# A change to a kernel

A Trainium2 kernel in raw Bass. Each change is traced through the code before it is run; then its result is given, and at the end why.

## The inputs

From the reference program:

~~~python
D_MODEL = 1024
BATCH = 1
SEQ = 128
DEPTH = 2
DEC_BATCH = 1
DEC_SEQ = 256
PAST_LEN = 128
GRID_W = 64
HEAD_DIM = 64
A_HEADS = 6
A_WIDTH = A_HEADS * HEAD_DIM
LORA_W = 64
LORA_A = 64
LORA_G = 128
N_DIR = 2
DECAY_SCALE = 0.606531
B_Q_HEADS = 6
B_KV_HEADS = 2
B_WIDTH = B_Q_HEADS * HEAD_DIM
KV_WIDTH = B_KV_HEADS * HEAD_DIM
ROPE_THETA = 10000.0
Q_BLOCK = 128
POOL_WINDOWS = (2, 4, 8, 16)
C_GROUPS = 4
C_GROUP_W = 64
C_WIDTH = C_GROUPS * C_GROUP_W
MIX_WIDTH = A_WIDTH + B_WIDTH + C_WIDTH
IN_SPLITS = (A_WIDTH, A_WIDTH, A_WIDTH, N_DIR * LORA_W, N_DIR * LORA_A, LORA_G,
             B_WIDTH, KV_WIDTH, KV_WIDTH, C_WIDTH)
IN_COLS = sum(IN_SPLITS)
N_GROUPS = 4
EXP_PER_GROUP = 4
N_EXPERTS = N_GROUPS * EXP_PER_GROUP
TOP_K_INNER = 2
D_EXPERT = 256
ALPHA = (2 * DEPTH) ** 0.25
BETA = (8 * DEPTH) ** -0.25
LN_EPS = 1e-5
GN_EPS = 64e-5
QK_EPS = 1e-6
kernel_name = "hybrid_rwkv7_gqa_pool_hmoe_diffusion_step"
F32 = jnp.float32
~~~

The reference program's inputs, by name, type and shape:

~~~text
x_prompt: float32 [1, 128, 1024]
x_sample: float32 [1, 256, 1024]
state_rwkv: float32 [1, 2, 2, 6, 64, 64]
cache_k: float32 [1, 2, 128, 2, 64]
cache_v: float32 [1, 2, 128, 2, 64]
c: float32 [1, 1024]
c_ctx: float32 [1024]
w_in: float32 [2, 1024, 2432]
w_out: float32 [2, 1024, 1024]
w_mod: float32 [2, 1024, 6144]
b_mod: float32 [2, 6144]
ln1_g: float32 [2, 1024]
ln1_b: float32 [2, 1024]
ln2_g: float32 [2, 1024]
ln2_b: float32 [2, 1024]
rw_w0: float32 [2, 2, 384]
rw_w2: float32 [2, 2, 64, 384]
rw_a0: float32 [2, 2, 384]
rw_a2: float32 [2, 2, 64, 384]
rw_g2: float32 [2, 128, 384]
rw_kk: float32 [2, 384]
rw_ka: float32 [2, 384]
rw_rk: float32 [2, 6, 64]
rw_gn_g: float32 [2, 384]
rw_gn_b: float32 [2, 384]
q_norm: float32 [2, 64]
k_norm: float32 [2, 64]
pool_w: float32 [2, 4, 64, 64]
pool_scale: float32 [2, 256]
rt_grp_w: float32 [2, 1024, 4]
rt_grp_b: float32 [2, 4]
rt_exp_w: float32 [2, 1024, 16]
rt_exp_b: float32 [2, 16]
moe_w1: float32 [2, 16, 1024, 256]
moe_w3: float32 [2, 16, 1024, 256]
moe_w2: float32 [2, 16, 256, 1024]
~~~

## The kernel

This version passes the check below. Parts that the changes do not touch are left out, as marked.

~~~python
from contextlib import ExitStack
import numpy as np
import concourse.bass as bass
from concourse import mybir
ALU = mybir.AluOpType
ACT = mybir.ActivationFunctionType
AX = mybir.AxisListType
F32 = mybir.dt.float32
U8 = mybir.dt.uint8
BF16 = mybir.dt.bfloat16
P = 128
DEPTH = 2
# ... lines 13 to 15 left out
T = SEQ + DEC
NT = T // P
GRID_W = 64
HD = 64
AH = 6
NJ = AH // 2
KVH = 2
GRP = 3
# ... lines 24 to 31 left out
LEVELS = 6
C = 64
# ... lines 34 to 57 left out
ORDER = [("mod", 0, i) for i in range(MOD_FIRST)]
# ... lines 59 to 72 left out
    slot_of, prev_of, last, turn, over = [], [], [-1] * (RING + EXTRA), 0, 0
    for n, (kind, _, _) in enumerate(ORDER):
        if kind in ("mod", "in", "out"):
            slot, turn = min(range(RING), key=lambda i: last[i] + USED_LATE.get(ORDER[last[i]], 0) if last[i] >= 0 else i - RING), 0
        elif kind in ("over13", "over2"):
# ... lines 78 to 82 left out
        last[slot] = n
# ... lines 84 to 92 left out
    kind, _, i = item
# ... lines 94 to 108 left out
def constants():
    f = np.float32
    ident = np.eye(P, dtype=f)
# ... lines 112 to 129 left out
        tt = np.arange(length)
# ... lines 131 to 138 left out
    s, tt = np.arange(P)[:, None], np.arange(P)[None, :]
# ... lines 140 to 144 left out
        same = s2 // (2 * b) == t2 // (2 * b)
# ... lines 146 to 148 left out
    before = np.stack([s2 < t2, s2 > t2], 1).astype(f)
    upto = np.stack([s2 <= t2, s2 >= t2], 1).astype(f)
    half_masks = np.stack([upto, upto, before], 2)
    half_ident = np.tile(np.eye(C, dtype=f), (2, 1))
# ... lines 153 to 159 left out
def build(nc, a, out):
    y_prompt, y_sample, new_state, new_k, new_v = out
    with ExitStack() as ctx:
        def sb(name, shape, dt=F32):
            return ctx.enter_context(nc.sbuf_tensor(name, shape, dt))
        def sem(name):
            return ctx.enter_context(nc.semaphore(name))
        psum = ctx.enter_context(nc.psum_tensor("bank", [P, 8, 512], F32))
        bank = [psum[:, i, :] for i in range(8)]
        n_mats = a["mats"].shape[1]
        cst = sb("cst", [P, n_mats])
        at = [0]
# ... lines 172 to 174 left out
        ident, head_ones, rot = const(P), const(P), const(P)
# ... lines 176 to 179 left out
        half_masks = const(2 * 3 * C).rearrange("p (d m n) -> p d m n", d=2, m=3)
        half_ident = const(C)
        token = const(NT)
        lev = sb("lev", [P, LEVELS, 4, C], U8)
# ... lines 184 to 191 left out
        mixed = u
# ... lines 193 to 200 left out
        plan = sb("plan", [1, 1 + OVERS], mybir.dt.int32)
        row_in = sb("row_in", [P, PASSES], mybir.dt.int32)
        row_out = sb("row_out", [P, PASSES], mybir.dt.int32)
        u_rows = nc.dram_tensor("u_rows", [T, D], F32).ap()
# ... lines 205 to 212 stand in the diff
        route_b = sb("route_b", [1, 20])
        ctx_k = sb("ctx_k", [P, P])
        ctx_v = sb("ctx_v", [P, P])
        state_nat = sb("state_nat", [P, NJ, P])
# ... lines 217 to 219 left out
        def view(*shape):
            n = int(np.prod(shape))
            v = region[:, off[0]:off[0] + n]
            off[0] += n
            assert off[0] <= REGION, off[0]
            if len(shape) == 2:
                v = v.rearrange("p (a b) -> p a b", a=shape[0])
            if len(shape) == 3:
                v = v.rearrange("p (a b c) -> p a b c", a=shape[0], b=shape[1])
            return v
        r_t = view(NJ, T)
        kk_t = view(NJ, T)
        v_t = view(NJ, T)
        kd_t = view(2, NJ, T)
        b_t = view(2, NJ, T)
# ... lines 235 to 239 left out
        y_tok = y_t.rearrange("p j n -> p (j n)").rearrange("p (t n) -> p t n", t=NT)
# ... lines 241 to 246 left out
        xx_m = view(NJ, 4, C)
        at_m = view(NJ, 4, C)
        ut_m = view(NJ, 2 * 4, C)
        be_kd = view(2, NJ, 2 * P)
        r_al = view(2 * 2, NJ, 2 * P)
        tok_m = view(2, NJ, 2 * P)
# ... lines 253 to 259 stand in the diff
        s_sum = view(NJ, 2, C)
# ... lines 261 to 324 left out
        rows = view(DEPTH, P)
# ... lines 326 to 343 left out
        tok_mm, a_mm, t_mm, x_mm, msc_mm, lv_mm = (sem("tok_mm"), sem("a_mm"), sem("t_mm"), sem("x_mm"),
                                                   sem("msc_mm"), sem("lv_mm"))
        ry_mm, sa_mm, st_mm, yo_mm = sem("ry_mm"), sem("sa_mm"), sem("st_mm"), sem("yo_mm")
# ... lines 347 to 352 left out
        over_mm, un_mm = sem("over_mm"), sem("un_mm")
# ... lines 354 to 360 stand in the diff
        g1_in, n1_in, g2_in, n2_in = sem("g1_in"), sem("n1_in"), sem("g2_in"), sem("n2_in")
# ... lines 362 to 372 left out
        scaled_up, at_up, x_up, si_up = sem("scaled_up"), sem("at_up"), sem("x_up"), sem("si_up")
        msc_up, rs_up, s_up, y_up = sem("msc_up"), sem("rs_up"), sem("s_up"), sem("y_up")
# ... lines 375 to 381 left out
        x_init = sem("x_init")
        def tiles(s):
            return ((0, 0), (1, 2), (2, 1))[s]
        def tc(t):
            return slice(t * P, (t + 1) * P)
# ... lines 387 to 407 left out
        def rows64(p):
            return slice(p * C, (p + 1) * C)
        def parity(hh, d):
            return hh if d == 0 else 1 - hh
        def chunk(n, d):
            s, hh = divmod(n, 2)
            return 2 * tiles(s)[d] + parity(hh, d)
        def step(l, n, j):
            return NJ * (6 * l + n) + j + 1
        def inner_step(l, n, j):
            return NJ * (5 * l + n - 1) + j + 1
        def lev_step(l, s, k, j):
# ... lines 420 to 425 stand in the diff
            kind, l, i = ORDER[n]
            if kind == "mod":
                return mod_mm, N_MOD * l + i + 1
            if kind == "in":
# ... lines 430 to 447 left out
        def row(eng, at_row, n, src, cols=P, to=0, done=None):
# ... lines 449 to 452 left out
        def _(sp):
            def item(n, first_expert=None):
                kind, l, i = ORDER[n]
# ... lines 456 to 467 left out
                def halves(dst, src):
# ... lines 469 to 474 left out
                elif kind == "in" and i == 2:
# ... lines 476 to 478 left out
                    for hq in range(GRP * KVH):
                        to = P * (hq % GRP) + HD * (hq // GRP)
# ... lines 481 to 544 left out
        def _(pool):
# ... lines 546 to 578 left out
            for l in range(DEPTH):
# ... lines 580 to 588 left out
                if l == 0:
                    pool.wait_ge(score_mm, 1)
                    pool.dma_start(y_rows.rearrange("(a p) n -> a p n", p=P),
# ... lines 592 to 602 stand in the diff
                                       g_sb.rearrange("p (k n) -> p k n", k=4)).then_inc(g_out, 16)
                pool.wait_ge(so_cp, l + 1)
# ... lines 605 to 608 left out
                pool.wait_ge(exp_up, 6 * (3 * l + 3))
                pool.wait_ge(g_out, 16 * (l + 1))
                pool.dma_start(rows_a, g_rows[0:2].unsqueeze(0).broadcast_to([P, 2, D])).then_inc(g1_in, 16)
                pool.wait_ge(proj_mm, NT * HALVES * l + 1)
                for k, name in enumerate(("ln1_g", "ln1_b")):
                    pool.dma_start(rows_b[:, k, :], a[name][l:l + 1].broadcast_to([P, D])).then_inc(n1_in, 16)
# ... lines 615 to 657 left out
        def _(pe):
# ... lines 659 to 662 left out
            def attention(l):
                def scores(u):
# ... lines 665 to 672 left out
                    for to, keys, at in spans:
                        for g in range(KVH):
                            rows = slice(g * HD, (g + 1) * HD)
# ... lines 676 to 725 left out
            def pooling_out(l):
                for c in range(2):
                    pe.wait_ge(pool_cp, 2 * l + c + 1)
                    for g in range(2):
                        rows_g = slice(g * HD, (g + 1) * HD)
                        last = pe.matmul(pool_bank(c)[rows_g, 0:T], pool_w[rows_g, c, :], pool_d[rows_g, c, :],
                                         start=True, stop=True)
                    last.then_inc(poolw_mm, 1)
# ... lines 734 to 755 stand in the diff
                        last = pe.transpose(bank[6][:, tc(j)], state_nat[:, j, :], ident)
                    last.then_inc(si_mm, 1)
# ... lines 758 to 773 stand in the diff
                        pe.wait_ge(scaled_up, 2 * n + 2)
                        pe.wait_ge(tok_cp, 4 * (n + 1))
                    else:
                        pe.wait_ge(msc_up, NJ * n + j)
                    for d in range(2):
                        for e in range(2):
                            for p in range(2):
                                pe.matmul(bank[6 + e][rows64(p), 3 * d * C:(3 * d + 1) * C],
                                          of(2, j, d, p)[rows64(e)], of(0, j, d, p)[rows64(e)], start=True, stop=True)
                        for e in range(2):
                            for p in range(2):
                                last = pe.matmul(bank[6 + e][rows64(p), (3 * d + 1) * C:(3 * d + 3) * C].rearrange("p (m n) -> p m n", m=2),
# ... lines 786 to 810 stand in the diff
                    pe.wait_ge(t_cp, lev_step(l, s, k, j))
# ... lines 812 to 818 left out
                for k in range(1, LEVELS):
                    first_product(k, 0)
                    if k > 1:
                        second_product(k - 1, NJ - 1)
# ... lines 823 to 828 stand in the diff
                    if 2 <= k < 2 + NJ:
                        masked(k - 2)
                second_product(LEVELS - 1, NJ - 1)
# ... lines 832 to 851 stand in the diff
                        if sub == 2:
                            pe.wait_ge(si_up, l + 1)
# ... lines 854 to 861 stand in the diff
                                    last = pe.matmul(bank[2 * j + e][rows64(parity(hh, d)), m * C:(m + 1) * C],
                                                     of(1 - m, j, d, parity(hh, d))[rows64(e)], s_t[rows64(e), j, d, :],
                                                     start=True, stop=True)
                        last.then_inc(ry_mm, 1)
# ... lines 866 to 872 stand in the diff
                            pe.wait_ge(x_up, lev_step(l, s, LEVELS - 1, j))
# ... lines 874 to 882 stand in the diff
                        if sub < 5:
                            for m in range(2):
                                for d in range(2):
                                    for e in range(2):
                                        rows = rows64(parity(hh, d))
                                        of_e = slice(j * P + e * C, j * P + (e + 1) * C)
                                        rhs = v_tok[rows, tiles(s)[d], of_e] if m == 0 else sa_s[rows, j, e * C:(e + 1) * C]
# ... lines 890 to 907 stand in the diff
# ... lines 908 to 921 left out
            def mod_turn(l, i, lo=0, dst=bank[7]):
# ... lines 923 to 926 left out
                pe.transpose(dst[:, lo:lo + P], mod_row[:, :], ident).then_inc(modt_mm, 1)
# ... lines 928 to 951 left out
            for l in range(DEPTH):
# ... lines 953 to 1105 left out
                    rwkv_step(l, s)
# ... lines 1107 to 1112 stand in the diff
                    w = item_in("out", l, half).rearrange("p (c n) -> p c n", c=KT)
                    for c in cs:
                        last = pe.matmul(proj_bank(t, half)[:, :], mixed[:, c, tc(t)], w[:, c, :], start=(c == NJ),
# ... lines 1116 to 1118 left out
                pe.wait_ge(y_up, step(l, 5, NJ - 1))
# ... lines 1120 to 1128 left out
                def project_tile(t, half):
                    project(t, half, ([] if t == 0 else others) + list(range(NJ))).then_inc(proj_mm, 1)
# ... lines 1131 to 1138 left out
                def token_rows(t):
                    for half in range(HALVES):
                        for q in range(4):
                            last = pe.transpose(bank[2 * t + half][:, tc(q)], u[:, 4 * half + q, tc(t)], ident)
                        last.then_inc(utok_mm, 1)
                for half in range(HALVES):
                    project_tile(0, half)
                for half in range(HALVES):
# ... lines 1147 to 1158 stand in the diff
                keep_running(bank[6], 3)
# ... lines 1160 to 1184 left out
                def hidden(p):
                    n = ROUNDS * l + p
                    of = {}
# ... lines 1188 to 1205 left out
                def down(p):
                    n = ROUNDS * l + p
                    of = {}
# ... lines 1209 to 1299 left out
        def _(act):
            def copy(dst, src):
                return act.activation(dst, src, ACT.Copy)
# ... lines 1303 to 1416 left out
            def attention(l):
                def width(u):
                    return P if u < GRP else T
                def exps(u):
                    act.wait_ge(max_up, NP * l + u + 1)
                    if u >= 2:
                        act.wait_ge(pt_mm, NP * l + u - 1)
                    for g in range(KVH):
                        act.activation(prob[u % 2][:, g, 0:width(u)], bank[score_bank(u) + g][:, 0:width(u)], ACT.Exp,
                                       bias=stat[:, 0, 2 * u + g:2 * u + g + 1], scale=HD ** -0.5,
                                       accum_out=stat[:, 1, 2 * u + g:2 * u + g + 1]).then_inc(prob_up, 1)
                def turned(u):
# ... lines 1429 to 1431 left out
                    for g in range(KVH):
                        copy(prob_t[u % 2][:, g, 0:width(u)], bank[6 + g][:, 0:width(u)]).then_inc(pt_cp, 1)
# ... lines 1434 to 1444 left out
                for c in range(2):
                    act.wait_ge(pool_mm, 2 * l + c + 1)
# ... lines 1447 to 1453 stand in the diff
                    with_t, sign = (((1, -1), (0, -1), (1, 1)), ((0, 1), (1, 1), (0, -1)))[d][kind]
                    act.activation(dst[:, :, tc(d)].rearrange("p j (c n) -> p j c n", c=2), runs[:, :, :, with_t:with_t + C], ACT.Exp,
                                   scale=sign * DECAY).then_inc(exp_up, 1)
# ... lines 1457 to 1460 left out
            def group_square(l, t):
                act.wait_ge(gn_c, NT * l + t + 1)
                act.activation(gn_q[:, t, :], y_tok[:, t, :], ACT.Square).then_inc(gn_sq, 1)
            def rwkv_step(l, s):
# ... lines 1465 to 1468 left out
                if s == 1:
# ... lines 1470 to 1472 left out
                    copy(state_out[:, :, :].rearrange("p j n -> p (j n)"), bank[7][:, 0:T]).then_inc(so_cp, 1)
                def tok(g):
                    w = 4 if g % 2 == 0 else 2
# ... lines 1476 to 1483 stand in the diff
                        if l + 1 < DEPTH and j == 1 and k >= 2:
                            mod_turned(l + 1, 4 * s + k - 2, 2 * P, bank[3])
# ... lines 1486 to 1506 stand in the diff
                for hh in range(2):
                    for j in range(NJ):
                        act.wait_ge(sa_mm, step(l, 2 * s + hh, j))
                        copy(sa_s[:, j, :], bank[2 * j][:, 4 * C:6 * C]).then_inc(sa_cp, 1)
# ... lines 1511 to 1522 left out
            for l in range(DEPTH):
                front(l)
                attention(l)
                for c in range(2):
                    act.wait_ge(poolw_mm, 2 * l + c + 1)
                    act.activation(mixed[:, 2 * NJ + c, :], pool_bank(c)[:, 0:T], ACT.Copy,
                                   scale=par[:, l, PSC + c:PSC + c + 1]).then_inc(poolw_cp, 1)
                act.wait_ge(gt_mm, l + 1)
                copy(g_sb, bank[4][0:KT, :]).then_inc(gt_cp, 1)
                act.wait_ge(rates_up, 2 * NJ * (l + 1))
                act.activation(edge, centre, ACT.Exp, scale=-DECAY).then_inc(edge_up, 1)
# ... lines 1534 to 1622 left out
        def _(dve):
            steps = [0]
            def mark(ins):
                steps[0] += 1
                ins.then_inc(vec_step, 1)
                return steps[0]
            def after(n=None):
                dve.wait_ge(vec_step, steps[0] if n is None else n)
            def link(ins):
                mark(ins)
                after()
# ... lines 1634 to 1746 left out
            def decays(l, d, j):
# ... lines 1748 to 1756 left out
                tt(run[:, lo:lo + NC, :], run[:, lo:lo + NC, :],
                   centre[:, lo:lo + NC].unsqueeze(2).broadcast_to([P, NC, C + 1]), ALU.subtract).then_inc(rates_up, 1)
# ... lines 1759 to 1767 left out
            def attention(l):
                def maxima(u):
                    w = P if u < GRP else T
                    at = slice(2 * u, 2 * u + 2)
# ... lines 1772 to 1774 left out
                    ts(stat[:, 0, at], stat[:, 2, at], HD ** -0.5, None, ALU.mult).then_inc(max_up, 1)
                def normal(u):
                    w = P if u < GRP else T
                    at = slice(2 * u, 2 * u + 2)
# ... lines 1779 to 1784 left out
                for u in range(NP + 1):
                    if u < NP:
# ... lines 1787 to 1807 stand in the diff
                c0, c1 = chunk(n, 0), chunk(n, 1) - 1
                return pairs[:, 5 * j + c0:15 + 5 * j + c1 + 1:15 + c1 - c0]
            def wide_pair(v):
                return v.unsqueeze(2).broadcast_to([P, 2, C])
            def group_norm_mean(l, t):
                y = y_tok[:, t, :].rearrange("p (h n) -> p h n", h=AH)
                link(dve.tensor_reduce(gn_mu[:, t, :], y, AX.X, ALU.add))
                stt(y, gn_mu[:, t, :].unsqueeze(2).broadcast_to([P, AH, HD]), -1.0 / HD, y, ALU.mult, ALU.add).then_inc(gn_c, 1)
# ... lines 1816 to 1819 left out
            def group_norm_scale(l, t):
# ... lines 1821 to 1823 left out
                tt(y, y, gn_var[:, t, :].unsqueeze(2).broadcast_to([P, AH, HD]), ALU.mult).then_inc(gn_up, 1)
# ... lines 1825 to 1840 stand in the diff
                    link(tt(pairs.rearrange("p (i c) -> p i c", c=NC - 1), edges[:, :, 0:NC - 1], edges[:, :, 1:NC], ALU.mult))
                if s == 1:
# ... lines 1843 to 1846 left out
                    last.then_inc(si_up, 1)
                for k in range(1, LEVELS):
                    if 3 <= k < 3 + NJ:
                        unmask(l, s, k - 3)
                    if s == 1 and k == 2:
                        dve.wait_ge(y_up, step(l, 1, NJ - 1))
# ... lines 1853 to 1916 stand in the diff
                for t in range(1, NT):
# ... lines 1918 to 1927 left out
                for j in range(NJ):
                    after(first_step + j + 1)
                    dve.wait_ge(g_mm, NJ * l + j + 1)
                    tt(mixed[:, j, :], y_f[:, j, :], bank[3 + j][:, 0:T], ALU.mult).then_inc(mixa_up, 1)
# ... lines 1932 to 2185 left out
~~~

## The check

Each version is built for the chip and then run in the instruction-level simulator with its race detector on. The run must end, and the outputs must be finite and agree with the reference within bounds. A version can fail by a data race, a semaphore race, a deadlock, NaN or inf, wrong values, a read of memory that it has not written, or a refusal by the build. The simulator fills memory that was never written with NaN and refuses most reads of bytes that still belong to an earlier tile. The race detector takes semaphore waits and drains, with what follows from them, as order. Queue order serves between TensorE's matmuls and transposes, except in the row-tile case below; on another engine it does not order a compute instruction's write after an earlier compute instruction's read, whatever the distance. It also counts as data races, when nothing orders them, two engines on one PSUM bank and 32-partition quadrant, reads included; two matmuls from different row tiles of one tiling mode into one bank and quadrant; and two Pool instructions in which different Q7 cores both read or both write the same 16 partitions, the cores being counted from each operand's start partition. A wait on an engine's compute instruction covers its earlier compute instructions. Most reads of SBUF or PSUM bytes last written under another tensor's name are refused, padding included.

## Change 1, to the kernel above

~~~diff
--- before.py
+++ after.py
@@ -205,8 +205,9 @@
         y_rows = nc.dram_tensor("y_rows", [2 * T, D], F32).ap()
         g_rows = nc.dram_tensor("g_rows", [4, D], F32).ap()
         one_less_ka = sb("one_less_ka", [P, NJ])
-        lora_w2 = sb("lora_w2", [P, NJ * P])
-        lora_a2 = sb("lora_a2", [P, NJ * P])
+        lora_wa = sb("lora_wa", [P, 2 * NJ * P])
+        lora_w2, lora_a2 = lora_wa[:, 0:NJ * P], lora_wa[:, NJ * P:2 * NJ * P]
+        xx_b = lora_wa[:, :].rearrange("p (j q n) -> p j q n", j=NJ, q=4)
         lora_g2 = sb("lora_g2", [P, NJ * P])
         pool_w = sb("pool_w", [P, 2, HD])
         route_w = sb("route_w", [P, KT, 20])
@@ -253,7 +254,8 @@
         masked_m = view(NJ, 2 * 2 * 3, C)
         lv_m = view(NJ, 2 * 2 * 2, C)
         g_sb = region[0:KT, off[0] - NJ * 8 * C:off[0] - NJ * 8 * C + 4 * P]
-        rs_m = view(NJ, 2 * 2, C)
+        be_b = view(NJ, 2 * P)
+        kd_b = mixed[:, 0:2, :].rearrange("p a b -> p (a b)").rearrange("p (j n) -> p j n", j=NJ)
         sa_s = view(NJ, P)
         s_t = view(NJ, 2, C)
         s_end = view(NJ, 2, C)
@@ -354,7 +356,7 @@
         head_cp, cond_up, front_cp = sem("head_cp"), sem("cond_up"), sem("front_cp")
         kh_cp, ckt_cp, prob_up, pt_cp, o_cp = sem("kh_cp"), sem("ckt_cp"), sem("prob_up"), sem("pt_cp"), sem("o_cp")
         pool_cp, poolw_cp = sem("pool_cp"), sem("poolw_cp")
-        edge_up, exp_up, tok_cp, t_cp = sem("edge_up"), sem("exp_up"), sem("tok_cp"), sem("t_cp")
+        edge_up, exp_up, tok_cp, t_cp, at_cp = sem("edge_up"), sem("exp_up"), sem("tok_cp"), sem("t_cp"), sem("at_cp")
         lv_cp, sa_cp, so_cp = sem("lv_cp"), sem("sa_cp"), sem("so_cp")
         gn_rt, gn_sq, ln_rt = sem("gn_rt"), sem("gn_sq"), sem("ln_rt")
         gt_cp, g_out = sem("gt_cp"), sem("g_out")
@@ -420,6 +422,22 @@
             return NJ * ((LEVELS - 1) * (3 * l + s) + k - 1) + j + 1
         def kinds_of(s):
             return r_al[:, 2 * (s % 2):2 * (s % 2) + 2]
+        def inverse_of(s):
+            return (xx_m, xx_b)[s % 2]
+        def be_of(s):
+            return (be_kd[:, 0], be_b)[s % 2]
+        def kd_of(s):
+            return (be_kd[:, 1], kd_b)[s % 2]
+        def fresh_pairs(j, which):
+            return psum[:, 2 * j:2 * j + 2, 2 * which * C:2 * (which + 1) * C].rearrange("p e (d n) -> p d e n", d=2)
+        def value_bank(j):
+            return bank[6 + j % 2]
+        def yo_place(j):
+            return (bank[6], bank[7], bank[4])[j][:, 6 * C:8 * C]
+        def yo_step(l, n, j):
+            return (2 * 6 + 1) * l + 2 * n + j + 1
+        def y_order(l, n, j):
+            return NJ * (6 * l + n) + (2, 3, 1)[j]
         def quads(ap):
             return ap.rearrange("p (m e) n -> p m e n", e=2)
         def used(n):
@@ -592,11 +610,11 @@
                                    a["zeros"].unsqueeze(0).broadcast_to([2 * NT, P, D])).then_inc(y_zero, 16)
                 for s in range(3):
                     for j in range(NJ):
-                        if s == 0:
+                        if s < 2:
                             pool.wait_ge(bonus_in, NJ * (l + 1))
                         else:
-                            pool.wait_ge(sa_mm, step(l, 2 * s - 1, j))
-                        pool.tensor_copy(xx_m[:, j], half_ident.unsqueeze(1).broadcast_to([P, 4, C])).then_inc(x_init, 1)
+                            pool.wait_ge(sa_mm, step(l, 1, j))
+                        pool.tensor_copy(inverse_of(s)[:, j], half_ident.unsqueeze(1).broadcast_to([P, 4, C])).then_inc(x_init, 1)
                     if s == 0:
                         pool.wait_ge(gt_cp, l + 1)
                         pool.dma_start(g_rows.rearrange("k (c p) -> c k p", p=P),
@@ -734,22 +752,25 @@
             def rwkv_step(l, s):
                 n = l * 3 + s
                 ra = kinds_of(s)
-                def of(kind, j, d, p):
-                    return (ra[:, 0], ra[:, 1], be_kd[:, 0], be_kd[:, 1])[kind][:, j, d * P + p * C:d * P + (p + 1) * C]
-                if s == 0:
-                    pe.wait_ge(poolw_cp, 2 * (l + 1))
-                pe.wait_ge(scaled_up, 2 * n + 1)
-                for j in range(NJ):
-                    if s > 0:
-                        pe.wait_ge(s_up, NJ * 5 * l + NJ * (2 * s - 1) + j + 1)
+                def of(kind, j, d, p, of_step=s):
+                    ra = kinds_of(of_step)
+                    return (ra[:, 0], ra[:, 1], be_of(of_step), kd_of(of_step))[kind][:, j, d * P + p * C:d * P + (p + 1) * C]
+                def removals(of_step, j):
+                    pe.wait_ge(scaled_up, 2 * (l * 3 + of_step) + 1)
+                    if of_step > 0:
+                        pe.wait_ge(x_up, lev_step(l, s, LEVELS - 1, j))
                     for which, (lhs, rhs) in enumerate(((1, 2), (2, 1))):
                         for d in range(2):
                             for e in range(2):
                                 for p in range(2):
                                     last = pe.matmul(bank[2 * j + e][rows64(p), (2 * which + d) * C:(2 * which + d + 1) * C],
-                                                     of(lhs, j, d, p)[rows64(e)], of(rhs, j, d, p)[rows64(e)],
+                                                     of(lhs, j, d, p, of_step)[rows64(e)], of(rhs, j, d, p, of_step)[rows64(e)],
                                                      start=True, stop=True)
                     last.then_inc(a_mm, 1)
+                if s == 0:
+                    pe.wait_ge(poolw_cp, 2 * (l + 1))
+                    for j in range(NJ):
+                        removals(0, j)
                 if s == 1:
                     pe.wait_ge(y_up, step(l, 1, NJ - 1))
                     for j in range(NJ):
@@ -758,16 +779,16 @@
                     for j in range(NJ):
                         last = pe.transpose(bank[7][:, tc(j)], s_end[:, j].rearrange("p d n -> p (d n)"), ident)
                     last.then_inc(so_mm, 1)
-                    pe.wait_ge(si_up, l + 1)
-                    pe.wait_ge(so_cp, l + 1)
                 elif s == 2:
                     pe.wait_ge(y_up, step(l, 3, NJ - 1))
                 def tok(g):
                     if g >= 2:
                         pe.wait_ge(tok_cp, 4 * n + g - 1)
+                    elif s == 1:
+                        pe.wait_ge(si_up if g == 0 else so_cp, l + 1)
                     for q in range(4 if g % 2 == 0 else 2):
                         jd = 4 * (g % 2) + q
-                        last = pe.transpose(bank[6 + g % 2][:, tc(q)], be_kd[:, g // 2, jd // 2, tc(jd % 2)], ident)
+                        last = pe.transpose(bank[6 + g % 2][:, tc(q)], (be_of, kd_of)[g // 2](s)[:, jd // 2, tc(jd % 2)], ident)
                     last.then_inc(tok_mm, 1)
                 def masked(j):
                     if j == 0:
@@ -786,25 +807,26 @@
                                                  of(3, j, d, p)[rows64(e)],
                                                  ra[rows64(e), :, j, d * P + p * C:d * P + (p + 1) * C], start=True, stop=True)
                     last.then_inc(msc_mm, 1)
-                tok(0)
-                tok(1)
+                xx = inverse_of(s)
                 def first_product(k, j):
                     if k == 1:
-                        pe.wait_ge(at_up, NJ * (n + 1))
+                        pe.wait_ge(at_up, NJ * n + j + 1)
+                        if s > 0:
+                            pe.wait_ge(s_up, NJ * 5 * l + NJ * (2 * s - 1) + j + 1)
                     else:
                         pe.wait_ge(x_up, lev_step(l, s, k - 1, j))
                     for d in range(2):
                         for e in range(2):
                             for p in range(2):
                                 pe.matmul(bank[2 * j + p][rows64(e), d * C:(d + 1) * C],
-                                          at_m[rows64(p), j, 2 * d + e, :], xx_m[rows64(p), j, 2 * d + e, :],
+                                          at_m[rows64(p), j, 2 * d + e, :], xx[rows64(p), j, 2 * d + e, :],
                                           start=True, stop=True)
                     if l + 1 < DEPTH and j == 1 and k >= 2:
                         mod_turn(l + 1, 4 * s + k - 2, 2 * P, bank[3])
                     if l + 1 < DEPTH and j == 2 and k <= 4:
                         mod_rows(l + 1, 4 * s + k - 1, bank[5][:, tc(2)])
                     for d in range(2):
-                        last = pe.transpose(bank[2 * j + d][:, tc(1)], xx_m[:, j, 2 * d:2 * d + 2, :].rearrange("p e n -> p (e n)"),
+                        last = pe.transpose(bank[2 * j + d][:, tc(1)], xx[:, j, 2 * d:2 * d + 2, :].rearrange("p e n -> p (e n)"),
                                             ident)
                     last.then_inc(t_mm, 1)
                 def second_product(k, j):
@@ -823,6 +845,9 @@
                     for j in range(1, NJ):
                         first_product(k, j)
                         second_product(k, j - 1)
+                        if k == 1 and j == 1:
+                            tok(0)
+                            tok(1)
                     if k == 1:
                         tok(2)
                         tok(3)
@@ -832,20 +857,23 @@
                 if l + 1 < DEPTH:
                     pe.wait_ge(modt_cp, N_MOD * (l + 1) + 4 * (s + 1))
                 def values(j):
-                    pe.wait_ge(msc_up, NJ * n + j + 1)
-                    pe.wait_ge(x_up, lev_step(l, s, LEVELS - 1, min(j + 1, NJ - 1)))
+                    pe.wait_ge(msc_up, NJ * (n + 1))
+                    if j == 2:
+                        pe.wait_ge(lv_cp, NJ * n + 1)
                     for hh in range(2):
                         for e in range(2):
                             for m, which in enumerate((2, 1)):
                                 for d in range(2):
                                     rows = rows64(parity(hh, d))
                                     at = ((2 * hh + e) * 2 + m) * C
-                                    last = pe.matmul(bank[3 + j][rows, at:at + C], masked_m[rows, j, 6 * e + 3 * d + which, :],
+                                    last = pe.matmul(value_bank(j)[rows, at:at + C], masked_m[rows, j, 6 * e + 3 * d + which, :],
                                                      v_tok[rows, tiles(s)[d], j * P + e * C:j * P + (e + 1) * C],
                                                      start=True, stop=True)
                     last.then_inc(lv_mm, 1)
                 for j in range(NJ):
                     values(j)
+                    if s < 2:
+                        removals(s + 1, j)
                 for hh in range(2):
                     sub = 2 * s + hh
                     def read(j):
@@ -854,8 +882,11 @@
                         else:
                             pe.wait_ge(s_up, NJ * 5 * l + NJ * (sub - 1) + j + 1)
                         if hh == 0:
-                            pe.wait_ge(x_up, lev_step(l, s, LEVELS - 1, min(2 * j + 1, NJ - 1)))
-                            pe.wait_ge(lv_cp, NJ * n + min(2 * j, NJ))
+                            pe.wait_ge(x_up, lev_step(l, s, LEVELS - 1, j))
+                            if s < 2:
+                                pe.wait_ge(at_up, NJ * (n + 1) + j + 1)
+                        if j == 2 and sub != 2:
+                            pe.wait_ge(y_up, y_order(l, sub - 1, 2))
                         for m in range(2):
                             for e in range(2):
                                 for d in range(2):
@@ -866,7 +897,7 @@
                     def solve(j):
                         if sub == 0:
                             pe.wait_ge(lv_cp, NJ * n + NJ)
-                            pe.wait_ge(x_up, lev_step(l, s, LEVELS - 1, NJ - 1))
+                            pe.wait_ge(at_up, NJ * (n + 1) + j + 1)
                         else:
                             pe.wait_ge(rs_up, inner_step(l, sub, j))
                         if hh == 0:
@@ -874,9 +905,8 @@
                         for e in range(2):
                             for d in range(2):
                                 rows = rows64(parity(hh, d))
-                                rhs = lv_m[rows, j, 4 * hh + 2 * e, :] if sub == 0 else rs_m[rows, j, 2 * e, :]
-                                last = pe.matmul(bank[2 * j][rows, (4 + e) * C:(5 + e) * C],
-                                                 xx_m[rows, j, 2 * d + e, :], rhs, start=True, stop=True)
+                                last = pe.matmul(bank[2 * j][rows, (4 + e) * C:(5 + e) * C], xx[rows, j, 2 * d + e, :],
+                                                 lv_m[rows, j, 4 * hh + 2 * e, :], start=True, stop=True)
                         last.then_inc(sa_mm, 1)
                     def outputs(j):
                         pe.wait_ge(sa_cp, step(l, sub, j))
@@ -890,18 +920,23 @@
                                         last = pe.matmul(bank[2 * j + d][rows64(e), 2 * C:3 * C],
                                                          tok_m[rows, 1 - m, j, d * P + e * C:d * P + (e + 1) * C], rhs,
                                                          start=(m == 0), stop=(m == 1))
-                            last.then_inc(st_mm, 1)
-                        if j == 2:
-                            pe.wait_ge(y_up, step(l, sub, 0))
-                        elif hh == 1:
-                            pe.wait_ge(y_up, step(l, sub - 1, j if j == 1 else 2))
+                            if j < 2:
+                                last.then_inc(st_mm, 1)
+                        if j < 2:
+                            if hh == 0:
+                                pe.wait_ge(lv_cp, NJ * (n + 1))
+                            else:
+                                pe.wait_ge(y_up, y_order(l, sub - 1, j))
                         for e in range(2):
                             for d in range(2):
                                 rows = rows64(parity(hh, d))
-                                last = pe.matmul(bank[6 + j % 2][rows, e * C:(e + 1) * C],
+                                last = pe.matmul(yo_place(j)[rows, e * C:(e + 1) * C],
                                                  masked_m[rows, j, 6 * e + 3 * d, :], sa_s[rows, j, e * C:(e + 1) * C],
                                                  start=True, stop=True)
-                        last.then_inc(yo_mm, 1)
+                        if j == 2 and sub < 5:
+                            last.then_inc(st_mm, 1)
+                        else:
+                            last.then_inc(yo_mm, 1)
                     if sub > 0:
                         for j in range(NJ):
                             read(j)
@@ -1107,6 +1142,8 @@
                 for j in range(NJ):
                     if j == 0:
                         pe.wait_ge(rs_up, inner_step(l, 5, NJ - 1))
+                    if j == 1:
+                        pe.wait_ge(y_up, y_order(l, 5, 2))
                     pe.matmul(bank[3 + j][:, 0:T], lora_g2[:, tc(j)], lo_g, start=True, stop=True).then_inc(g_mm, 1)
                 pe.wait_ge(poolw_cp, 2 * (l + 1))
                 def project(t, half, cs):
@@ -1147,12 +1184,12 @@
                     project_tile(1, half)
                 turn_tile(2 * l + 1, 0)
                 project_tile(2, 0)
-                project_tile(2, 1)
                 turn_tile(2 * l + 1, 1)
                 route_logits(0)
+                project_tile(2, 1)
                 route_logits(1)
+                token_rows(0)
                 turn_tile(2 * l + 1, 2)
-                token_rows(0)
                 token_rows(1)
                 route_logits(2)
                 token_rows(2)
@@ -1447,7 +1484,7 @@
                     copy(pool_d[:, c, :], pool_bank(c)[:, 0:T]).then_inc(pool_cp, 1)
                 heads(2)
             def exps(s, kind):
-                dst = be_kd[:, 0] if kind == 2 else kinds_of(s)[:, kind]
+                dst = be_of(s) if kind == 2 else kinds_of(s)[:, kind]
                 for d in range(2):
                     t = tiles(s)[d]
                     runs = run[:, 18 * d:18 * d + 18, :].rearrange("p (j c) n -> p j c n", j=NJ)[:, :, 2 * t:2 * t + 2, :]
@@ -1476,8 +1513,12 @@
                     act.wait_ge(tok_mm, 4 * n + g + 1)
                     copy(tok_m[:, g // 2].rearrange("p j n -> p (j n)")[:, 512 * (g % 2):512 * (g % 2) + w * P],
                          bank[6 + g % 2][:, 0:w * P]).then_inc(tok_cp, 1)
-                tok(0)
-                tok(1)
+                def removals_in(of_step, j):
+                    act.wait_ge(a_mm, NJ * (l * 3 + of_step) + j + 1)
+                    act.activation(quads(at_m[:, j]), fresh_pairs(j, 0), ACT.Copy).then_inc(at_cp, 1)
+                if s == 0:
+                    for j in range(NJ):
+                        removals_in(0, j)
                 for k in range(1, LEVELS):
                     for j in range(NJ):
                         act.wait_ge(t_mm, lev_step(l, s, k, j))
@@ -1486,21 +1527,23 @@
                         if l + 1 < DEPTH and j == 2 and k <= 4:
                             mod_rows(l + 1, 4 * s + k - 1, bank[5][:, tc(2)])
                         copy(ut_m[:, j].rearrange("p (b q) n -> p b (q n)", b=2), psum[:, 2 * j:2 * j + 2, 0:4 * C]).then_inc(t_cp, 1)
+                        if k == 1 and j == 1:
+                            tok(0)
+                            tok(1)
                     if k == 1:
                         tok(2)
                         tok(3)
-                    if s < 2 and k == LEVELS - 1:
-                        act.wait_ge(msc_mm, NJ * (n + 1))
-                        exps(s + 1, 2)
-                        exps(s + 1, 1)
-                        exps(s + 1, 0)
+                    if s < 2 and k <= 3:
+                        exps(s + 1, 3 - k)
                 for j in range(NJ):
                     act.wait_ge(lv_mm, NJ * n + j + 1)
                     if s == 0 and j == 0:
                         act.wait_ge(g_out, 16 * (l + 1))
-                    if s == 1 and j == 0:
-                        act.wait_ge(y_up, step(l, 0, NJ - 1))
-                    copy(lv_m[:, j].rearrange("p q n -> p (q n)"), bank[3 + j][:, :]).then_inc(lv_cp, 1)
+                    if s > 0 and j == 0:
+                        act.wait_ge(y_up, step(l, 2 * s - 1, NJ - 1))
+                    copy(lv_m[:, j].rearrange("p q n -> p (q n)"), value_bank(j)[:, :]).then_inc(lv_cp, 1)
+                    if s < 2:
+                        removals_in(s + 1, j)
                 if s == 1:
                     group_square(l, 0)
                     group_sqrt(l, 0)
@@ -1787,21 +1830,25 @@
                         maxima(u)
                     if u >= 1:
                         normal(u - 1)
-            def scaled(l, s):
+            def scaled(l, s, part):
                 n = l * 3 + s
                 ra = kinds_of(s)
-                dve.wait_ge(exp_up, 6 * n + 4)
-                for d in range(2):
-                    t = tiles(s)[d]
-                    mark(tt(be_kd[:, 1, :, tc(d)], be_kd[:, 0, :, tc(d)], kd_t[:, d, :, tc(t)], ALU.mult))
-                    tt(be_kd[:, 0, :, tc(d)], be_kd[:, 0, :, tc(d)], b_t[:, d, :, tc(t)], ALU.mult)
-                    last = stt(ra[:, 1, :, tc(d)], kk_t[:, :, tc(t)], -1.0, ra[:, 1, :, tc(d)], ALU.mult, ALU.mult)
-                last.then_inc(scaled_up, 1)
-                dve.wait_ge(exp_up, 6 * (n + 1))
-                for d in range(2):
-                    part = ra[:, 0, :, tc(d)]
-                    last = tt(part, part, r_t[:, :, tc(tiles(s)[d])], ALU.mult)
-                last.then_inc(scaled_up, 1)
+                if part < 2:
+                    dve.wait_ge(exp_up, 6 * n + 4)
+                    t = tiles(s)[part]
+                    mark(tt(kd_of(s)[:, :, tc(part)], be_of(s)[:, :, tc(part)], kd_t[:, part, :, tc(t)], ALU.mult))
+                    mark(tt(be_of(s)[:, :, tc(part)], be_of(s)[:, :, tc(part)], b_t[:, part, :, tc(t)], ALU.mult))
+                    last = stt(ra[:, 1, :, tc(part)], kk_t[:, :, tc(t)], -1.0, ra[:, 1, :, tc(part)], ALU.mult, ALU.mult)
+                    if part == 0:
+                        mark(last)
+                    else:
+                        last.then_inc(scaled_up, 1)
+                else:
+                    dve.wait_ge(exp_up, 6 * (n + 1))
+                    for d in range(2):
+                        of_r = ra[:, 0, :, tc(d)]
+                        last = tt(of_r, of_r, r_t[:, :, tc(tiles(s)[d])], ALU.mult)
+                    last.then_inc(scaled_up, 1)
             def end_of(n, j):
                 return edge[:, 18 * 0 + 6 * j + chunk(n, 0):18 + 6 * j + chunk(n, 1) + 1:18 + chunk(n, 1) - chunk(n, 0)]
             def next_of(n, j):
@@ -1825,16 +1872,17 @@
             def rwkv_step(l, s):
                 n = l * 3 + s
                 if s == 0:
-                    scaled(l, s)
-                for j in range(NJ):
-                    dve.wait_ge(x_init, NJ * n + j + 1)
-                    dve.wait_ge(a_mm, NJ * n + j + 1)
-                    for e in range(2):
-                        b = bank[2 * j + e]
-                        dve.copy_predicated(quads(xx_m[:, j])[:, :, e, :], lev[:, 0, 2:4, :],
-                                            b[:, 2 * C:4 * C].rearrange("p (d n) -> p d n", d=2))
-                        last = dve.tensor_copy(quads(at_m[:, j])[:, :, e, :], b[:, 0:2 * C].rearrange("p (d n) -> p d n", d=2))
-                    last.then_inc(at_up, 1)
+                    for part in range(3):
+                        scaled(l, s, part)
+                def removals_in(of_step, j):
+                    m = NJ * (l * 3 + of_step) + j + 1
+                    dve.wait_ge(x_init, m)
+                    dve.wait_ge(at_cp, m)
+                    dve.copy_predicated(quads(inverse_of(of_step)[:, j]), lev[:, 0, 2:4, :].unsqueeze(2).broadcast_to([P, 2, 2, C]),
+                                        fresh_pairs(j, 1)).then_inc(at_up, 1)
+                if s == 0:
+                    for j in range(NJ):
+                        removals_in(0, j)
                 if s == 0:
                     dve.wait_ge(edge_up, l + 1)
                     edges = edge.rearrange("p (i c) -> p i c", c=NC)
@@ -1853,64 +1901,86 @@
                         group_norm_mean(l, 0)
                     for j in range(NJ):
                         dve.wait_ge(x_mm, lev_step(l, s, k, j))
-                        dve.copy_predicated(quads(xx_m[:, j]), lev[:, k, 2:4, :].unsqueeze(2).broadcast_to([P, 2, 2, C]),
+                        dve.copy_predicated(quads(inverse_of(s)[:, j]), lev[:, k, 2:4, :].unsqueeze(2).broadcast_to([P, 2, 2, C]),
                                             psum[:, 2 * j:2 * j + 2, 0:2 * C].rearrange("p e (d n) -> p d e n", d=2)).then_inc(x_up, 1)
+                    if s < 2 and k >= 3:
+                        scaled(l, s + 1, k - 3)
                 if s < 2:
-                    scaled(l, s + 1)
+                    for j in range(NJ):
+                        removals_in(s + 1, j)
                 if s == 1:
                     group_norm_var(l, 0)
                     group_norm_scale(l, 0)
-                for hh in range(2):
+                def solved_for(hh):
                     sub = 2 * s + hh
+                    for j in range(NJ):
+                        dve.wait_ge(ry_mm, inner_step(l, sub, j))
+                        dve.wait_ge(lv_cp, NJ * n + j + 1)
+                        rest = lv_m[:, j, 4 * hh:4 * hh + 4, :].rearrange("p (e m) n -> p e (m n)", e=2)
+                        tt(rest, psum[:, 2 * j:2 * j + 2, 0:2 * C], rest, ALU.add).then_inc(rs_up, 1)
+                def states(hh):
+                    sub = 2 * s + hh
+                    for j in range(NJ):
+                        dve.wait_ge(st_mm, NJ * 5 * l + NJ * sub + j + 1)
+                        fresh = psum[:, 2 * j:2 * j + 2, 2 * C:3 * C]
+                        to = s_end if sub == 1 else s_t
+                        times = end_of(sub, j) if sub == 1 else next_of(sub, j)
+                        if sub == 0:
+                            tt(to[:, j], fresh, wide_pair(times), ALU.mult).then_inc(s_up, 1)
+                        else:
+                            link(tt(s_sum[:, j], fresh, s_t[:, j], ALU.add))
+                            tt(to[:, j], s_sum[:, j], wide_pair(times), ALU.mult).then_inc(s_up, 1)
+                def result(hh, j):
+                    sub = 2 * s + hh
+                    fresh = yo_place(j).rearrange("p (e n) -> p e n", e=2)
+                    rest = lv_m[:, j, 4 * hh:4 * hh + 4, :].rearrange("p (e m) n -> p e m n", e=2)[:, :, 1, :]
                     if sub > 0:
-                        for j in range(NJ):
-                            dve.wait_ge(ry_mm, inner_step(l, sub, j))
-                            dve.wait_ge(lv_cp, NJ * n + j + 1)
-                            dve.wait_ge(y_up, step(l, sub - 1, j))
-                            after()
-                            tt(rs_m[:, j].rearrange("p (e m) n -> p e (m n)", e=2), psum[:, 2 * j:2 * j + 2, 0:2 * C],
-                               lv_m[:, j, 4 * hh:4 * hh + 4, :].rearrange("p (e m) n -> p e (m n)", e=2),
-                               ALU.add).then_inc(rs_up, 1)
-                    if sub < 5:
-                        for j in range(NJ):
-                            dve.wait_ge(st_mm, NJ * 5 * l + NJ * sub + j + 1)
-                            fresh = psum[:, 2 * j:2 * j + 2, 2 * C:3 * C]
-                            to = s_end if sub == 1 else s_t
-                            times = end_of(sub, j) if sub == 1 else next_of(sub, j)
-                            if sub == 0:
-                                tt(to[:, j], fresh, wide_pair(times), ALU.mult).then_inc(s_up, 1)
-                            else:
-                                link(tt(s_sum[:, j], fresh, s_t[:, j], ALU.add))
-                                tt(to[:, j], s_sum[:, j], wide_pair(times), ALU.mult).then_inc(s_up, 1)
-                    for j in range(NJ):
-                        dve.wait_ge(yo_mm, step(l, sub, j))
-                        fresh = bank[6 + j % 2][:, 0:2 * C].rearrange("p (e n) -> p e n", e=2)
-                        rest = lv_m[:, j, 4 * hh:4 * hh + 4, :] if sub == 0 else rs_m[:, j]
-                        rest = rest.rearrange("p (e m) n -> p e m n", e=2)[:, :, 1, :]
-                        if sub > 0:
-                            dve.wait_ge(rs_up, inner_step(l, sub, j))
-                        def part(d):
-                            rows = slice(0, P) if s == 0 else rows64(parity(hh, d))
-                            return rows, y_tok[rows, tiles(s)[d], tc(j)].rearrange("p (e n) -> p e n", e=2)
-                        if sub in (0, 2, 3):
-                            for d in range(1 if s == 0 else 2):
-                                rows, dst = part(d)
-                                last = tt(dst, fresh[rows], rest[rows], ALU.add)
-                            last.then_inc(y_up, 1)
-                        else:
-                            tt(rest, fresh, rest, ALU.add).then_inc(y_up, 1)
-                            dve.wait_ge(y_up, step(l, sub, j))
-                            for d in range(1 if s == 0 else 2):
-                                rows, dst = part(d)
-                                mark(tt(dst, dst, rest[rows], ALU.add))
+                        dve.wait_ge(rs_up, inner_step(l, sub, j))
+                    if j == 2 and sub < 5:
+                        dve.wait_ge(st_mm, NJ * 5 * l + NJ * (sub + 1))
+                    def part(d):
+                        rows = slice(0, P) if s == 0 else rows64(parity(hh, d))
+                        return rows, y_tok[rows, tiles(s)[d], tc(j)].rearrange("p (e n) -> p e n", e=2)
+                    if sub in (0, 2, 3):
+                        if j < 2:
+                            dve.wait_ge(yo_mm, yo_step(l, sub, j))
+                        for d in range(1 if s == 0 else 2):
+                            rows, dst = part(d)
+                            last = tt(dst, fresh[rows], rest[rows], ALU.add)
+                        last.then_inc(y_up, 1)
+                    elif s == 0:
+                        rows, dst = part(0)
+                        dve.wait_ge(y_up, step(l, 0, NJ - 1))
+                        link(tt(dst, dst, rest, ALU.add))
+                        if j < 2:
+                            dve.wait_ge(yo_mm, yo_step(l, sub, j))
+                        tt(dst, dst, fresh, ALU.add).then_inc(y_up, 1)
+                    else:
+                        if j < 2 or sub == 5:
+                            dve.wait_ge(yo_mm, yo_step(l, sub, j))
+                        tt(rest, fresh, rest, ALU.add).then_inc(y_up, 1)
+                        dve.wait_ge(y_up, y_order(l, sub, j))
+                        for d in range(2):
+                            rows, dst = part(d)
+                            mark(tt(dst, dst, rest[rows], ALU.add))
+                if s > 0:
+                    solved_for(0)
+                states(0)
+                result(0, 2)
+                solved_for(1)
+                result(0, 0)
+                result(0, 1)
+                if s < 2:
+                    states(1)
+                result(1, 2)
+                result(1, 0)
+                result(1, 1)
                 after()
             def unmask(l, s, j):
                 n = l * 3 + s
                 dve.wait_ge(msc_mm, NJ * n + j + 1)
-                for e in range(2):
-                    last = tt(masked_m[:, j, 6 * e:6 * e + 6, :].rearrange("p m n -> p (m n)"), bank[6 + e][:, 0:6 * C],
-                              half_masks.rearrange("p d m n -> p (d m n)"), ALU.mult)
-                last.then_inc(msc_up, 1)
+                tt(masked_m[:, j].rearrange("p (e m) n -> p e (m n)", e=2), psum[:, 6:8, 0:6 * C],
+                   half_masks.rearrange("p d m n -> p (d m n)").unsqueeze(1).broadcast_to([P, 2, 6 * C]), ALU.mult).then_inc(msc_up, 1)
             def heads_norm(l):
                 for j in range(NJ):
                     mark(ts(v_t[:, j, :], v_t[:, j, :], par[:, l, GNB + j:GNB + j + 1], None, ALU.add))
~~~

### Trace

1. The hunks, in order.
- `lora_w2` and `lora_a2` become halves of `lora_wa`; `xx_b` views the same 768 columns as (3, 4, 64).
- `rs_m` (768) is replaced by `be_b` (768); `kd_b` views `mixed[:, 0:2]` (2·384 = 3·256).
- New semaphore `at_cp`.
- Helpers: `inverse_of`, `be_of`, `kd_of` alternate by step; `fresh_pairs`; `value_bank` (6, 7, 6); `yo_place` (banks 6, 7, 4, columns 6C:8C); `yo_step`; `y_order`.
- Pool: identity into `inverse_of(s)`, new waits.
- PE: `removals` of step s+1 moves behind `values(j)`; `tok(0/1)` move into level 1; `read`, `solve`, `outputs` get new waits; for j = 2 `st_mm` moves to the last output matmul.
- PE tail: `g_mm` j = 1 waits on `y_up`; projection calls are reordered.
- ACT: copies `at_m`; `exps(s + 1, 3 - k)` at k ≤ 3; `lv_m` from `value_bank`.
- DVE: `scaled` in three parts; `removals_in`, `solved_for`, `states`, `result`; a single-instruction `unmask`.

2. Counts. `yo_mm` gets 2 increments for each of sub 0..4 and 3 for sub 5: 13 a layer, as `(2 * 6 + 1) * l` says. Sub 0 gives 1, 2; sub 5 gives 11, 12, 13. `st_mm` still gets 3 for each sub < 5. DVE runs `result` in the order j = 2, 0, 1, so `y_up` rises 1, 2, 3 in that order, which is `(2, 3, 1)[j]`. `exps` keeps the kind order 2, 1, 0, so `6 * n + 4` means kinds 2 and 1 are done. All counts agree.

3. Can the new order deadlock? In level 1 PE issues first(1,0), first(1,1), second(1,0), tok 0, tok 1, first(1,2). ACT copies j = 0, j = 1, tok 0, tok 1, j = 2, which matches. `scaled(l, s+1, 0)` at k = 3 needs the exps of k = 1, 2; part 2 at k = 5 needs k = 3. `removals(s+1, j)` needs `scaled_up` from part 1 (k = 4) and `x_up` of level 5, both issued before DVE's `removals_in`. `read(2)` of sub 1 waits `y_up` ≥ 1, given by `result(0, 2)` ahead of `solved_for(1)`. `outputs(0)` of sub 1 waits `y_up` ≥ 2, given after `solved_for(1)`, which needs only `ry_mm`. No cycle appears.

4. `removals(s+1, j)` writes banks 2j, 2j+1 after `x_up` at level 5, which follows ACT's `t_cp` read through `x_mm`. Bank 3's `mod_turned` read is covered by the `modt_cp` wait before `values`. Row tile e goes to bank 2j+e, one row tile per bank. ACT reads after `a_mm`, DVE after `at_cp`, so the two readers are serial. The next PE writers wait `at_up` ≥ `NJ * (n + 1) + j + 1`: `solve` for sub 0 (4, 5, 6), `read` for sub 2 (7, 8, 9). The view `p d e n` matches `quads` (`p m e n`). Both operands are fp32 reads of PSUM by engines that have that port.

5. `values(j)` in banks 6 and 7. It waits `msc_up` ≥ `NJ * (n + 1)`, the end of DVE's `unmask` reads. `values(2)` reuses bank 6 after `lv_cp` ≥ `NJ * n + 1`. `outputs(0)` and `outputs(1)` then write banks 6, 7 after `lv_cp` ≥ `NJ * (n + 1)` (hh = 0) or the `y_order` of the previous half (hh = 1). These are ordered.

6. The alternating buffers. `xx_m` is reset for s = 2 after `sa_mm` ≥ `step(l, 1, j)`, its last reader being `solve` of sub 1. `exps(2, 2)` writes `be_kd[:, 0]` at s = 1, k = 1 after a `t_mm` wait that covers all PE reads of step 0; the same holds for `r_al[:, 0:2]`. `be_b` is written by `exps(1, 2)` before `scaled` reads it under `exp_up`, and `kd_b` by `scaled` before `scaled_up`. DVE rewrites `mixed[:, j]` after `g_mm`, behind step 1's PE reads. The lines that read and reload `lora_w2`/`lora_a2`, increment `bonus_in` and place `rows_a` are left out, so the `xx_b` reset and the earlier `rows_a` DMA stay undecided.

7. `yo_place(2)` is bank 4. Against other engines: DVE's `states` read of banks 4, 5 waits `st_mm` j = 2, now attached to the last output matmul; `read(2)` waits `y_order(l, sub - 1, 2)`; steps 1 and 2 open with a full `y_up` wait; `g_mm` j = 1 waits `y_order(l, 5, 2)`. Those pairs close.

8. Does `outputs(2)` conflict with itself on TensorE? Take l = 0, sub = 0, hh = 0. The state matmuls are `pe.matmul(bank[2 * j + d][rows64(e), 2 * C:3 * C], tok_m[rows, ...], rhs)` with `rows = rows64(parity(hh, d))`.
- d = 0: operands on partitions 0–63, row tile 0, bank 4, outputs on 0–63 (e = 0) and 64–127 (e = 1).
- d = 1: row tile 64, bank 5.
The output matmuls follow: `pe.matmul(yo_place(j)[rows, e * C:(e + 1) * C], masked_m[rows, ...], sa_s[rows, ...])`.
- d = 0: row tile 0, bank 4, partitions 0–63.
- d = 1: row tile 64, bank 4, partitions 64–127.
Both kinds are 64×64 tiles. Bank 4, partitions 64–127, is thus written by the state matmul (m = 1, d = 0, e = 1) from row tile 0 and, four instructions later, by the output matmul (e = 0, d = 1) from row tile 64. The waits between the two loops stand under `if j < 2:`; for j = 2 there is none, and the state loop no longer increments anything. The last wait, `sa_cp`, precedes both. The Trainium skill, "PSUM — Partial Sum Buffer", says that software must keep different row tiles from accessing one bank at the same time and that the rule goes by bank and quadrant, so columns 2C:3C against 6C:8C do not separate them. The check gives no queue order across row tiles of one tiling mode in one bank and quadrant. This pair is unordered on every schedule, and repeats for sub 1..4 (hh = 1 on partitions 0–63). For j = 0, 1 the outputs go to banks 6, 7, apart from the state banks.

9. The rest. `solved_for(hh)` adds in place in columns `4 * hh:4 * hh + 4` of `lv_m`; `solve` and `result` read them after `rs_up`, and `result(0, j)` touches the other four. ACT overwrites `lv_m` after `y_up` ≥ `step(l, 2 * s - 1, 2)`. `unmask` takes one PSUM input and a broadcast source. In `scaled`, the write of `be_of(s)` follows a read of it on DVE with only a `mark`; `tt` is defined in lines left out. The bodies of `turn_tile` and `route_logits` are left out too, and they run after step 8's pair.

10. Weighing. Counts, shapes and the wait graph hold, so the build and the run up to the first `outputs(2)` should go through. The undecided places of steps 6 and 9 would at most be further races. The cross-row-tile writes into bank 4 are certain and are met at layer 0, sub 0, j = 2. The forecast is a data race reported on PSUM bank 4.

Verdict before the run: it fails with a data race (chance of passing: 10 in 100).

### Result

The version failed with a data race.

~~~text
PsumBankConflict: PSUM bank conflict (core 0): PE WRITE(bank) and the earlier PE WRITE(bank) both use PSUM bank 4, partitions 64-95, and nothing orders them: the earlier instruction is PE instruction #1447 and engine PE is only synchronized with PE instructions through #1417. PSUM collision: two Tensor Engine matmuls from different row tiles (stationary operands at SBUF partitions 0 and 64, tiling mode 64x64) write the same PSUM bank quadrant (partitions 64-127 and 64-127) without ordering. The PE array runs different row tiles of one tiling mode concurrently; on trn2 this is NRT error 1004 (PSUM_COLLISION) at 4 or more fp32 columns per matmul and silently wrong sums at 1-2 columns.
Prior Instruction I-2799 :  PE Matmult out=[dt.float32@bank_set+264320:[[4096, 64], [1, 64]]] in=[dt.float32@region_set+27374:[[28800, 64], [1, 64]], dt.float32@region_set+21486:[[28800, 64], [1, 64]]] start_tensor_calc=False stop_tensor_calc=True tile_size=(64, 64) tile_position=(0, 64) 
Current Instruction I-2803 :  PE Matmult out=[dt.float32@bank_set+264576:[[4096, 64], [1, 64]]] in=[dt.float32@region_set+1870510:[[28800, 64], [1, 64]], dt.float32@region_set+1867374:[[28800, 64], [1, 64]]] start_tensor_calc=True stop_tensor_calc=True tile_size=(64, 64) tile_position=(64, 64) 
~~~

## Trying a fix

Step 8 found it. I-2799 (`tile_position=(0, 64)`, `start_tensor_calc=False`) is its state matmul, I-2803 (`tile_position=(64, 64)`) its output matmul, on bank 4. For j = 2 the outputs must wait for the states; `st_mm` must stay late for DVE's sake, so a separate semaphore serves.

~~~diff
--- before.py
+++ after.py
@@ -347,4 +347,5 @@
                                                    sem("msc_mm"), sem("lv_mm"))
         ry_mm, sa_mm, st_mm, yo_mm = sem("ry_mm"), sem("sa_mm"), sem("st_mm"), sem("yo_mm")
+        state_two_mm = sem("state_two_mm")
         si_mm, so_mm, yt_mm, g_mm = sem("si_mm"), sem("so_mm"), sem("yt_mm"), sem("g_mm")
         proj_mm, tr_mm, gt_mm = sem("proj_mm"), sem("tr_mm"), sem("gt_mm")
@@ -923,4 +924,7 @@
                             if j < 2:
                                 last.then_inc(st_mm, 1)
+                            else:
+                                last.then_inc(state_two_mm, 1)
+                                pe.wait_ge(state_two_mm, 5 * l + sub + 1)
                         if j < 2:
                             if hh == 0:
~~~

The wait covers the last state matmul and all earlier ones, so the row tiles meet bank 4 in order. Five increments a layer match `5 * l + sub + 1`, and the increment precedes its wait in the PE queue, so no deadlock follows. DVE still reads after the late `st_mm`. One more semaphore is needed. The larger risk is a second fault behind left-out lines, such as the reload of `lora_wa` or the reordered tail; a pass is somewhat more likely. Chance of passing: 72 in 100.

The patched version passed the check.

The run confirms that `state_two_mm` orders the j = 2 pair and that the counts hold; the patched version was not run on a chip. It cures the fault, keeps `yo_place` whole and leaves `st_mm` late. It gives up the overlap of the state and output matmuls at j = 2. The wait could stand one matmul later: the first output (e = 0, d = 0) shares the row tile of bank 4's state matmuls.

## Why change 1 failed

Software must keep matmuls of different row tiles of one tiling mode from writing one bank and quadrant at the same time, whatever the columns; the message and the Trainium skill, "PSUM — Partial Sum Buffer", both give the rule. The kernel before the change sent these outputs to `bank[6 + j % 2]`, apart from the state banks. The same page reports error 1004 at four or more fp32 columns, and these matmuls have 64, so a chip is exposed whenever the two overlap.

The trace in hindsight. Step 8 decided it, with the right pair of matmuls. Step 3 says that `solved_for(1)` "needs only `ry_mm`"; it also waits for `lv_cp`, whose copies do not depend on the results of either half, so its finding of no deadlock stands. Steps 6 and 9 left open what rested on left-out lines (the readers and reload of `lora_w2`/`lora_a2`, `bonus_in`, `rows_a`, `tt`, `turn_tile`, `route_logits`). The patched version keeps the `xx_b` reset, `scaled` and the reordered projection calls unchanged, so the check accepts them there; that settles nothing about the chip. The failing run stopped at the first conflict and did not reach the repeats for sub 1..4; the patched version ran through them.

To carry over. When the output of a matmul that uses part of the array's rows moves into spare columns of a PSUM bank, list the row tile (operand start partition) and output partitions of every neighbouring matmul into that bank. Different row tiles of one tiling mode on one bank and quadrant need an order made by waits or an explicit drain, or else separate banks or quadrants; disjoint columns and queue order do not serve.
